# A change to a kernel

A Trainium2 kernel in raw Bass. Each change is traced through the code before it is run; then its result is given, and at the end why.

## The inputs

From the reference program:

~~~python
D_MODEL = 1024
BATCH = 1
SEQ = 512
DEPTH = 2
N_MIXERS = 3
N_HEADS = 8
HEAD_DIM = 128
WIDTH = N_HEADS * HEAD_DIM
ROPE_THETA = 10000.0
NORM_EPS = 1e-6
Q_BLOCK = 128
MOBA_BLOCK = 256
MOBA_TOPK = 3
MOBA_Q_CHUNK = 8
DIFF_SUB_DIM = HEAD_DIM // 2
DIFF_LAMBDA_STD = 0.1
kernel_name = "hybrid_moba_fox_diffattn_gated"
_drawn_inputs = setup_inputs
def setup_inputs(seed: int = 0) -> dict:
    key = jax.random.key(seed)
    ks = jax.random.split(key, 20)
    na, nbl, nc = _layers_of(0), _layers_of(1), _layers_of(2)
    f32 = jnp.float32
    w_in_scale = D_MODEL ** -0.5
    w_out_scale = WIDTH ** -0.5
    def gain(k, shape):
        return 1.0 + 0.02 * jax.random.normal(k, shape, f32)
    return {
        "x": jax.random.normal(ks[0], (BATCH, SEQ, D_MODEL), f32),
        "norm_g": gain(ks[1], (DEPTH, D_MODEL)),
        "w_out": jax.random.normal(ks[2], (DEPTH, WIDTH, D_MODEL), f32) * w_out_scale,
        "a_w_in": jax.random.normal(ks[3], (na, D_MODEL, 4 * WIDTH), f32) * w_in_scale,
        "a_q_norm": gain(ks[4], (na, HEAD_DIM)),
        "a_k_norm": gain(ks[5], (na, HEAD_DIM)),
        "b_w_in": jax.random.normal(ks[6], (nbl, D_MODEL, 4 * WIDTH + N_HEADS), f32) * w_in_scale,
        "b_f_bias": jax.random.uniform(ks[7], (nbl, N_HEADS), f32, minval=1.0, maxval=4.0),
        "b_q_norm": gain(ks[8], (nbl, HEAD_DIM)),
        "b_k_norm": gain(ks[9], (nbl, HEAD_DIM)),
        "c_w_in": jax.random.normal(ks[10], (nc, D_MODEL, 4 * WIDTH), f32) * w_in_scale,
        "c_q_norm": gain(ks[11], (nc, DIFF_SUB_DIM)),
        "c_k_norm": gain(ks[12], (nc, DIFF_SUB_DIM)),
        "c_lambda_q1": DIFF_LAMBDA_STD * jax.random.normal(ks[13], (nc, DIFF_SUB_DIM), f32),
        "c_lambda_k1": DIFF_LAMBDA_STD * jax.random.normal(ks[14], (nc, DIFF_SUB_DIM), f32),
        "c_lambda_q2": DIFF_LAMBDA_STD * jax.random.normal(ks[15], (nc, DIFF_SUB_DIM), f32),
        "c_lambda_k2": DIFF_LAMBDA_STD * jax.random.normal(ks[16], (nc, DIFF_SUB_DIM), f32),
        "c_subln": gain(ks[17], (nc, HEAD_DIM)),
    }
def setup_inputs(seed=0):
    import zlib
    import numpy as np
    out = dict(_drawn_inputs(seed))
    spreads = {}
    factors = {'norm_g': 5.593, 'a_q_norm': 8.0, 'a_k_norm': 8.0, 'b_q_norm': 8.0, 'b_k_norm': 8.0}
    for name, (base, spread) in spreads.items():
        noise = np.random.default_rng([zlib.crc32(name.encode()), seed]).standard_normal(out[name].shape)
        drawn = base * np.exp(spread * noise) if base else spread * noise
        out[name] = __import__('jax').numpy.asarray(drawn.astype(out[name].dtype))
    for name, factor in factors.items():
        out[name] = (out[name] * factor).astype(out[name].dtype)
    return out
~~~

## The kernel

This version passes the check below. Parts that the changes do not touch are left out, as marked.

~~~python
from contextlib import ExitStack
import concourse.bass as bass
import concourse.mybir as mybir
P = 128
SEQ = 512
DM = 1024
HEADS = 8
LAYERS = 2
TILES = SEQ // P
KC = DM // P
CH = 4 * P
OUT_CHUNKS = DM // CH
JOBS = HEADS + OUT_CHUNKS
WARM_UPS = 2
RAW = 4
UNSCALED = 2
EPS = 1e-6
SCALE = float(P) ** -0.5
MASKED = -3.0e38
NO_MIN = 3.0e38
LO_ROW = 32
TRI = sum(P * (t + 1) for t in range(TILES))
F32 = mybir.dt.float32
F32R = mybir.dt.float32r
BF16 = mybir.dt.bfloat16
ALU = mybir.AluOpType
ACT = mybir.ActivationFunctionType
AX = mybir.AxisListType
S_AT = {3: (3, 0), 2: (4, 0), 1: (5, 0), 0: (5, 256)}
T_ORDER = (3, 2, 1, 0)
PT_AT = {0: (3, 0), 1: (4, 0), 2: (5, 0), 3: (5, 256)}
P_COL = {t: sum(P * (u + 1) for u in range(t)) for t in range(TILES)}
PT_COL = {j: sum(SEQ - P * i for i in range(j)) for j in range(TILES)}
PT_GROUPS = ((0,), (1,), (2, 3))
POOL_FIRST = {0: 1, 1: 1, 2: 2, 4: 2, 6: 2}
DVE_FIRST = (3, 5, 7)
NEXT_W = ((3, 4), (5, 6), (7,), ())
QUAD = 32
QUADS = P // QUAD
def build_trunk(nc, x, norm_g, w_out, a_w_in, a_q_norm, a_k_norm, b_w_in, b_f_bias, b_q_norm,
                b_k_norm, rope_cos, rope_sin, out):
    with ExitStack() as ctx:
        def sb(name, shape, dt=F32):
            return ctx.enter_context(nc.sbuf_tensor(name, shape, dt))
        def sem(name):
            return ctx.enter_context(nc.semaphore(name))
        xs = sb("xs", [P, TILES, DM])
        hT_hi = sb("hT_hi", [P, KC, SEQ], F32R)
        hT_lo = sb("hT_lo", [P, KC, SEQ], F32R)
        w_raw = sb("w_raw", [P, RAW, CH])
        w_hi = sb("w_hi", [P, 2, KC, CH], F32R)
        w_lo = sb("w_lo", [P, 2, KC, CH], F32R)
        with nc.sbuf_tensor("first_raw", [P, KC, CH], F32) as first_raw, \
             nc.sbuf_tensor("wf_raw", [P, KC, HEADS], F32) as wf_raw, \
             nc.sbuf_tensor("gains", [P, 2, P], F32) as gains:
            pass
        yT_hi = sb("yT_hi", [P, HEADS, SEQ], F32R)
        yT_lo = sb("yT_lo", [P, HEADS, SEQ], F32R)
        qkn = sb("qkn", [P, TILES, 2, P])
        rot = sb("rot", [P, 2, 2, P])
        v_hi = sb("v_hi", [P, 2, TILES, P], F32R)
        v_lo = sb("v_lo", [P, 2, TILES, P], F32R)
        qkT_hi = sb("qkT_hi", [P, 2, SEQ], F32R)
        qkT_lo = sb("qkT_lo", [P, 2, SEQ], F32R)
# ... lines 65 to 71 left out
        gain_col = sb("gain_col", [P, KC])
        r_row = sb("r_row", [P, UNSCALED * P])
        r_raw = sb("r_raw", [P, UNSCALED])
        eps_raw = sb("eps_raw", [P, UNSCALED, 2])
        strip = sb("strip", [P, SEQ])
        junk = sb("junk", [P, 2, P], BF16)
# ... lines 78 to 90 left out
        banks = ctx.enter_context(nc.psum_tensor("banks", [P, 8, SEQ], F32))
        Z_BANK, Y_BANK, QT_BANK, SPARE_BANK = 2, 3, 6, 6
        GAIN_BANK = 2
        FORGET_BANK = 4
# ... lines 95 to 107 left out
        rawhi_set = sem("rawhi_set")
        rawlo_set = sem("rawlo_set")
        gain_in = [sem(f"gain_in{n}") for n in range(LAYERS)]
        qk_gain_in = sem("qk_gain_in")
# ... lines 112 to 164 left out
        block = ctx.enter_context(nc.Block())
        def wait(eng, s, n):
            if not isinstance(n, int) or n > 0:
                eng.wait_ge(s, n)
        def f32(ap):
            return ap.bitcast(F32)
        def bcast(ap, n):
            return ap.unsqueeze(1).broadcast_to([ap.shape[0], n, ap.shape[1]])
        def qkv_bank(layer, h, t):
            return (0, 1, 3, 4)[t] if layer == 0 and isinstance(h, int) and h == 0 else t % 2
        def raw_chunk(j, k):
            if isinstance(j, int) and j < 2:
                return first_raw[:, k, :] if j == 0 else (w_raw[:, k, :] if k < RAW else first_raw[:, k - RAW, :])
            return w_raw[:, k % RAW, :]
        def turn_bank(layer, t):
            return 3 if layer == 0 and t == 1 else QT_BANK
        def unit_bank(c, t):
            return {(0, 3): SPARE_BANK, (1, 0): SPARE_BANK + 1}.get((c, t), t)
        out_parts = [(unit_bank(c, t), t, slice(c * CH, (c + 1) * CH)) for c in range(OUT_CHUNKS) for t in range(TILES)]
        bank, t, cols = out_parts.pop()
# ... lines 185 to 192 left out
        c_rows = nc.dram_tensor("c_rows", (HEADS, SEQ), F32, kind="Internal").ap()
        def normed(layer, t):
            if t % 2 == 0:
                return qkn[:, :, :, :].rearrange("p a b n -> p (a b n)")
            return probs[:, 0:DM]
        def turned(t, k):
            if t == 0:
                bank, col = (6, 7, 5, 1)[k // 2], k % 2 * P
            else:
                bank, col = turn_bank(0, t) + k // 4, k % 4 * P
            return banks[:, bank, col:col + P]
        r_rows = nc.dram_tensor("r_rows", (P, UNSCALED), F32, kind="Internal").ap()
        def unscaled(layer, t):
            return layer == 0 and t < UNSCALED
        def scaled_count(layer, t):
            return (TILES - UNSCALED + t if layer else t - UNSCALED) + 1
        def heads_loop(eng, layer, first, period, last):
            first(layer)
            period(layer, 0, 0)
            with eng.Fori(0, HEADS // 2 - 1) as i:
                for s in range(2):
                    period(layer, 2 * i + 1 + s, 1 - s)
            last(layer)
        @block.sync
        def _(sp):
            w_in = (a_w_in, b_w_in)
            def load_job(layer, h, src_of, bias=False, ks=range(KC)):
                j = JOBS * layer + h
                for k in ks:
                    sp.wait_ge(wlo_set, KC * j + k - RAW + 1)
                    load_chunk(w_raw[:, k % RAW, :], src_of(k), raw_in[k % RAW])
                    if bias and k == RAW:
                        load_c(h - 1)
            def load_chunk(dst, src, loaded):
                if len(src.shape) == 3:
                    dst = dst.rearrange("p (g n) -> p g n", n=P)
                sp.dma_start(dst, src).then_inc(loaded, 16)
            def load_first(ks):
                for k in ks:
                    load_chunk(first_raw[:, k, :], head_src(0, 0)(k), first_in[k])
            def head_src(layer, h):
                def src(k):
                    rows = w_in[layer][0, k * P:(k + 1) * P, 0:4 * DM].rearrange("p (g n) -> p g n", g=4)
                    return rows[:, :, bass.ds(h * P, P)]
                return src
            def out_src(layer, c):
                return lambda k: w_out[layer, k * P:(k + 1) * P, c * CH:(c + 1) * CH]
            def load_x(t):
                sp.dma_start(xs[:, t, :], x[0, t * P:(t + 1) * P, :]).then_inc(x_in[t], 16)
            def load_second():
                for k in range(RAW):
                    load_chunk(w_raw[:, k, :], head_src(0, 1)(k), raw_in[k])
                sp.wait_ge(wlo_set, 4)
                sp.wait_ge(wlo_odd, 1)
                for k in range(RAW, KC):
                    load_chunk(first_raw[:, k - RAW, :], head_src(0, 1)(k), first_in[k - RAW])
                sp.wait_ge(rawrs_set, UNSCALED)
                sp.dma_start(r_rows, r_raw[:, :]).then_inc(r_stored, 16)
                sp.wait_ge(r_stored, 16)
                sp.dma_start(r_row[:, :], r_rows.rearrange("p t -> (p t)").partition_broadcast(P)).then_inc(r_in, 16)
            def load_tables():
                for m in range(2):
                    sp.dma_start(gains[:, m, :], (a_q_norm, a_k_norm)[m][0].partition_broadcast(P)).then_inc(tables_in, 16)
                sp.dma_start(cos_t[:, :, 1, :], rope_cos.rearrange("(t p) n -> p t n", p=P)).then_inc(tables_in, 16)
                sp.dma_start(sin_t[:, :, 1, :], rope_sin.rearrange("(t p) n -> p t n", p=P)).then_inc(tables_in, 16)
            def load_forget():
                sp.dma_start(wf_raw[:, :, :], b_w_in[0, :, 4 * DM:].rearrange("(k p) n -> p k n", p=P)).then_inc(small_in, 16)
                sp.dma_start(fbias[:, :], b_f_bias[0].rearrange("(h o) -> h o", o=1)).then_inc(small_in, 16)
# ... lines 261 to 273 left out
            def load_c(h):
                wait(sp, bias_set, h)
                sp.dma_start(c_row, c_rows[bass.ds(h, 1), :].rearrange("o n -> (o n)").partition_broadcast(P)).then_inc(c_in, 16)
            for layer in range(LAYERS):
# ... lines 278 to 280 left out
                    sp.wait_ge(f_step, 4)
                    sp.dma_start(c_rows, f_all).then_inc(c_stored, 16)
                    sp.wait_ge(c_stored, 16)
                    load_c(0)
                with sp.Fori(2, HEADS) as h:
                    load_job(layer, h, head_src(layer, h), bias=layer == 1)
                for c in range(OUT_CHUNKS):
                    load_job(layer, HEADS + c, out_src(layer, c), bias=layer == 1 and c == 0)
                if layer + 1 < LAYERS:
                    load_job(layer + 1, 0, head_src(layer + 1, 0), ks=range(RAW))
                    sp.wait_ge(ylo_set, HEADS * (layer + 1))
                    sp.dma_start(gz[:, :, :].rearrange("p a n -> p (a n)"),
                                 norm_g[layer + 1].partition_broadcast(P)).then_inc(gain_in[layer + 1], 16)
                    sp.dma_start(cos_t[:, 0, 0, :], b_q_norm[0].partition_broadcast(P)).then_inc(qk_gain_in, 16)
                    sp.dma_start(cos_t[:, 0, 1, :], b_k_norm[0].partition_broadcast(P)).then_inc(qk_gain_in, 16)
            for n, (_, t, cols) in enumerate(out_parts):
                sp.wait_ge(x_added, TILES * OUT_CHUNKS * (LAYERS - 1) + n + 1)
                sp.dma_start(out[0, t * P:(t + 1) * P, cols], xs[:, t, cols]).then_inc(out_saved, 16)
            sp.wait_ge(out_saved, 16 * len(out_parts))
        @block.tensor
        def _(pe):
            def three(dst, pairs, first, last):
                n = len(pairs)
                for m, ((ah, al), (bh, bl)) in enumerate(pairs):
                    pe.matmul(dst, ah, bh, start=first and m == 0, stop=False)
                    pe.matmul(dst, ah, bl, start=False, stop=False)
                    mm = pe.matmul(dst, al, bh, start=False, stop=last and m == n - 1)
                return mm
            def warm_up():
                for _ in range(WARM_UPS):
                    pe.transpose(banks[:, Y_BANK, 0:P], ident[:, :], ident[:, :])
            def turn_gain():
                pe.wait_ge(gain_in[0], 16)
                pe.transpose(banks[:, GAIN_BANK, 0:KC], gz[0:KC, 0, 0:P], ident[0:KC, 0:KC]).then_inc(gain_turned, 1)
            def turn_hidden(layer, t):
                for half in range(2):
                    turn_half(layer, t, half)
            def turn_half(layer, t, half):
                if unscaled(layer, t):
                    buf = xs[:, t, :]
                    pe.wait_ge(x_half[half] if t == 0 else x_in[t], 16)
                else:
                    buf = normed(layer, t)
                    pe.wait_ge(xn_set, 2 * scaled_count(layer, t) - 1 + half)
                if layer:
                    wait(pe, hTlo_set, 2 * (t - 1) + half + 1 if t else 0)
                    wait(pe, rawlo_set, 0 if t else KC * TILES)
                else:
                    wait(pe, rawlo_set, KC * (t - 2) + 4 * half + 4 if t > 1 else 0)
                for k in range(4):
                    c = half * 4 + k
                    dst = banks[:, turn_bank(layer, t) + half, k * P:(k + 1) * P] if layer else turned(t, c)
                    mm = pe.transpose(dst, buf[:, c * P:(c + 1) * P], ident[:, :])
                mm.then_inc(hT_turned, 1)
            def qkv_part(layer, h, slot, t, ks):
                for k in ks:
                    if isinstance(h, int) and h == 0:
                        if layer == 0:
                            pe.wait_ge(rawlo_set, KC * t + k + 1)
                        elif k % 4 == 0:
                            pe.wait_ge(hTlo_set, 2 * t + k // 4 + 1)
                    mm = three(banks[:, qkv_bank(layer, h, t), 0:3 * P],
                               [((hT_hi[:, k, t * P:(t + 1) * P], hT_lo[:, k, t * P:(t + 1) * P]),
                                 (w_hi[:, slot, k, 0:3 * P], w_lo[:, slot, k, 0:3 * P]))], k == 0, k == KC - 1)
                if k == KC - 1:
                    mm.then_inc(a_done, 1)
            def qkv(layer, h, slot, t):
                a = TILES * (HEADS * layer + h) + t
                wait(pe, qkn_set, a - 1)
                if isinstance(a, int) and a == TILES:
                    for k in range(KC):
                        first_w(1, k)
                        qkv_part(layer, h, slot, t, (k,))
                    return
                if t == 0:
                    pe.wait_ge(wlo_set, KC * (JOBS * layer + h + 1))
                qkv_part(layer, h, slot, t, range(KC))
            def first_w(j, k):
                if k in DVE_FIRST:
                    pe.wait_ge(wlo_odd, len(DVE_FIRST) * j + DVE_FIRST.index(k) + 1)
                else:
                    pe.wait_ge(wlo_set, KC * j + sum(by for n, by in POOL_FIRST.items() if n <= k))
            def zproj(layer, h, slot):
                g = HEADS * layer + h
                wait(pe, gate_set, g)
                mm = three(banks[:, Z_BANK, :],
                           [((w_hi[:, slot, k, 3 * P:], w_lo[:, slot, k, 3 * P:]),
                             (hT_hi[:, k, :], hT_lo[:, k, :])) for k in range(KC)], True, True)
                mm.then_inc(z_done, 1)
            def turn_first_qk():
                pe.wait_ge(qkn_set, TILES)
                for m in range(2):
                    for t in range(TILES):
                        mm = pe.transpose(banks[:, QT_BANK + m, t * P:(t + 1) * P], qkn[:, t, m, :], ident[:, :])
                mm.then_inc(qk_turned, 1)
            def scores(layer, h, s):
                g = HEADS * layer + h
                pe.wait_ge(qkTlo_set, 2 * (g + 1))
                wait(pe, pTlo_set, 3 * g)
                wait(pe, y_gated, g)
                for t in T_ORDER:
                    bank, col = S_AT[t]
# ... lines 383 to 392 left out
            def turn_probs(layer, h):
                g = HEADS * layer + h
                pe.wait_ge(probs_set, TILES * (g + 1))
                for js in PT_GROUPS:
                    for j in js:
                        bank, col = PT_AT[j]
                        for t in range(j, TILES):
                            mm = pe.transpose(banks[:, bank, col + (t - j) * P:col + (t - j + 1) * P],
                                              probs[:, P_COL[t] + j * P:P_COL[t] + (j + 1) * P], ident[:, :])
                    mm.then_inc(p_turned, 1)
# ... lines 403 to 414 left out
            def project(layer, c, t, ks, first, last):
                mm = three(banks[:, unit_bank(c, t), :],
                           [((yT_hi[:, k, t * P:(t + 1) * P], yT_lo[:, k, t * P:(t + 1) * P]),
                             (w_hi[:, c, k, :], w_lo[:, c, k, :])) for k in ks], first, last)
                if last:
                    mm.then_inc(o_done, 1)
            def project_part(bank, t, cols):
                w = slice(cols.start - CH, cols.stop - CH)
                mm = three(banks[:, bank, 0:w.stop - w.start],
                           [((yT_hi[:, k, t * P:(t + 1) * P], yT_lo[:, k, t * P:(t + 1) * P]),
                             (w_hi[:, 1, k, w], w_lo[:, 1, k, w])) for k in range(HEADS)], True, True)
                mm.then_inc(o_done, 1)
            def forget():
                pe.wait_ge(wf_split, 2)
                pe.wait_ge(hTlo_set, 2 * TILES)
                pe.wait_ge(pTlo_set, 3 * HEADS)
                for k in range(KC):
                    pe.matmul(banks[0:LO_ROW + HEADS, FORGET_BANK, :], wf[:, k, :], hT_hi[:, k, :], start=k == 0, stop=False)
                    mm = pe.matmul(banks[0:LO_ROW + HEADS, FORGET_BANK, :], wf[:, k, :], hT_lo[:, k, :],
                                   start=False, stop=k == KC - 1)
                mm.then_inc(f_done, 1)
            def first(layer):
                if layer == 0:
                    pe.wait_ge(consts_set, 1)
                    turn_gain()
                    warm_up()
                    turn_hidden(layer, 0)
                    first_w(0, 0)
                    qkv_part(layer, 0, 0, 0, (0,))
                    turn_hidden(layer, 1)
                    for k in (1, 2):
                        first_w(0, k)
                        qkv_part(layer, 0, 0, 0, (k,))
                    qkv_part(layer, 0, 0, 1, range(3))
                    for k in range(3, KC):
                        if k == 6:
                            turn_hidden(layer, 2)
                        first_w(0, k)
                        qkv_part(layer, 0, 0, 0, (k,))
                        qkv_part(layer, 0, 0, 1, (k,))
                    qkv_part(layer, 0, 0, 2, range(4))
                    turn_hidden(layer, 3)
                    qkv_part(layer, 0, 0, 2, range(4, KC))
                    qkv_part(layer, 0, 0, 3, range(KC))
                else:
                    qkv(layer, 0, 0, 0)
                    turn_hidden(layer, TILES - 1)
                    qkv(layer, 0, 0, 1)
                    forget()
                    qkv(layer, 0, 0, 2)
                    qkv(layer, 0, 0, 3)
                zproj(layer, 0, 0)
                if layer == 0:
                    turn_first_qk()
            def period(layer, h, s):
                qkv(layer, h + 1, 1 - s, 0)
                qkv(layer, h + 1, 1 - s, 1)
                scores(layer, h, s)
                qkv(layer, h + 1, 1 - s, 2)
                qkv(layer, h + 1, 1 - s, 3)
                turn_probs(layer, h)
                zproj(layer, h + 1, 1 - s)
                values(layer, h, s)
            def last(layer):
# ... lines 479 to 504 left out
                for t in range(1, TILES):
                    pe.wait_ge(x_added, u + 1 + t)
                    if layer + 1 == LAYERS and t == TILES - 1:
                        for part in out_parts[-2:]:
                            project_part(*part)
                    else:
                        project(layer, 1, t, range(HEADS), True, True)
                    if layer + 1 < LAYERS:
# ... lines 513 to 516 left out
        def _(act):
            def split_w(layer, h, slot, ks):
                j = JOBS * layer + h
                for k in ks:
                    if k == 0:
                        if isinstance(h, int) and h < 2:
                            wait(act, o_done, TILES * (OUT_CHUNKS * (layer - 1) + h + 1))
                        else:
                            wait(act, z_done, HEADS * layer + h - 1)
                    raw = raw_chunk(j, k)
                    if isinstance(j, int) and j == 0:
                        act.wait_ge(first_in[k], 16)
                    elif isinstance(j, int) and j == 1:
                        act.wait_ge(first_in[k - RAW] if k >= RAW else raw_in[k], 32 if k >= RAW else 16)
                    else:
                        act.wait_ge(raw_in[k % RAW], 16 * (2 * (j - 1) + k // RAW))
                    act.activation(w_hi[:, slot, k, :], raw, ACT.Copy).then_inc(whi_set, 1)
            def square_x(layer, t):
                if layer == 1:
                    act.wait_ge(x_added, TILES * OUT_CHUNKS * layer - TILES + t + 1)
                elif t == 0:
                    for half in range(2):
                        act.wait_ge(x_half[half], 16)
                else:
                    act.wait_ge(x_in[t], 16)
                if unscaled(layer, t):
                    if t == 3:
                        act.wait_ge(rawsq_set, 1)
                    squares = (pT_hi, pT_lo, probs, pT_hi)[t][:, 0:DM]
                    act.activation(squares, xs[:, t, :], ACT.Square, scale=DM ** -0.5,
                                   accum_out=ssx[:, t, 0:1]).then_inc(rawsq_set, 1)
                else:
                    act.activation(hT_hi[:, :, t * P:(t + 1) * P], xs[:, t, :].rearrange("p (k n) -> p k n", k=KC),
                                   ACT.Square, scale=DM ** -0.5, accum_out=ssx[:, t, 0:1]).then_inc(xsq_set, 1)
            def split_hidden(layer, t):
                for half in range(2):
                    split_half(layer, t, half)
# ... lines 554 to 565 left out
            def read_qkv(layer, h, s, t):
                a = TILES * (HEADS * layer + h) + t
                act.wait_ge(a_done, a + 1)
                wait(act, rstd_set, a - 1)
                wait(act, ssq_set, a)
                for m in range(2):
                    sq = act.activation(junk[:, m, :], banks[:, qkv_bank(layer, h, t), m * P:(m + 1) * P],
                                        ACT.Square, scale=SCALE, accum_out=ssq[:, t % 2, m:m + 1])
                sq.then_inc(ssq_set, 1)
                v = banks[:, qkv_bank(layer, h, t), 2 * P:3 * P]
                if unscaled(layer, t):
                    if isinstance(h, int) and h == 0:
                        act.wait_ge(rawrs_set, t + 1)
                    act.activation(v_hi[:, s, t, :], v, ACT.Copy, scale=r_raw[:, t:t + 1]).then_inc(vhi_set, 1)
                else:
                    act.activation(v_hi[:, s, t, :], v, ACT.Copy).then_inc(vhi_set, 1)
            def split_qk(layer, h):
                g = HEADS * layer + h
                for m in range(2):
                    act.wait_ge(qk_turned, g + 1)
                    act.activation(qkT_hi[:, m, :], banks[:, QT_BANK + m, :], ACT.Copy).then_inc(qkThi_set, 1)
            def exps(layer, h):
                g = HEADS * layer + h
                for n, t in enumerate(T_ORDER):
                    part = probs[:, P_COL[t]:P_COL[t] + P * (t + 1)]
                    act.wait_ge(max_set, TILES * g + n + 1)
                    act.activation(part, part, ACT.Exp, bias=negmax[:, t:t + 1], scale=-1.0,
                                   accum_out=rowsum[:, t:t + 1]).then_inc(exp_set, 1)
            def split_probs(layer, h):
                g = HEADS * layer + h
                for n, js in enumerate(PT_GROUPS):
                    w = sum(SEQ - j * P for j in js)
                    c = PT_COL[js[0]]
                    act.wait_ge(p_turned, 3 * g + n + 1)
                    act.activation(pT_hi[:, c:c + w], banks[:, PT_AT[js[0]][0], 0:w], ACT.Copy).then_inc(pThi_set, 1)
            def normalise(layer, h):
                g = HEADS * layer + h
                for n, t in enumerate(T_ORDER):
                    p = probs[:, P_COL[t]:P_COL[t] + P * (t + 1)]
                    act.wait_ge(rinv_set, TILES * g + n + 1)
                    act.activation(p, p, ACT.Copy, scale=rinv[:, t:t + 1]).then_inc(probs_set, 1)
            def split_y(layer, h):
                g = HEADS * layer + h
                act.wait_ge(y_gated, g + 1)
                act.activation(yT_hi[:, bass.ds(h, 1), :].rearrange("p a n -> p (a n)"), gz[:, 1, :],
                               ACT.Copy).then_inc(yhi_set, 1)
            def exp_z(layer, h):
                g = HEADS * layer + h
                act.wait_ge(z_done if layer else zr_set, g + 1)
                wait(act, gate_set, g)
                act.activation(gz[:, 0, :], banks[:, Z_BANK, :], ACT.Exp, scale=-1.0).then_inc(ez_set, 1)
                act.wait_ge(ez_set, g + 1)
                act.activation(gz[:, 0, :], gz[:, 0, :], ACT.Copy, bias=1.0).then_inc(ez1_set, 1)
            def first(layer):
                if layer == 0:
                    act.dma_start(gz[0:KC, 0, 0:P], norm_g[0].rearrange("(k n) -> k n", k=KC)).then_inc(gain_in[0], 16)
                    act.wait_ge(gain_set, 1)
                    split_w(layer, 0, 0, (0,))
                    split_half(layer, 0, 0)
                    split_w(layer, 0, 0, (1,))
                    split_half(layer, 0, 1)
                    split_w(layer, 0, 0, (2,))
                    split_hidden(layer, 1)
                    split_w(layer, 0, 0, (3, 4, 5))
                    square_x(layer, 2)
                    split_w(layer, 0, 0, (6, 7))
                    square_x(layer, 0)
                    square_x(layer, 3)
                    split_hidden(layer, 2)
                    square_x(layer, 1)
                    read_qkv(layer, 0, 0, 0)
                    read_qkv(layer, 0, 0, 1)
                    split_w(layer, 1, 1, (0, 1))
                    split_hidden(layer, 3)
                    split_w(layer, 1, 1, (2, 3, 4))
                    read_qkv(layer, 0, 0, 2)
                    split_w(layer, 1, 1, (5,))
                    read_qkv(layer, 0, 0, 3)
                    act.wait_ge(small_in, 32)
                    act.activation(wf[:, :, 0:HEADS], wf_raw[:, :, :], ACT.Copy).then_inc(wf_split, 1)
                else:
                    read_qkv(layer, 0, 0, 0)
                    split_hidden(layer, TILES - 1)
                    split_w(layer, 1, 1, (0, 1))
                    read_qkv(layer, 0, 0, 1)
                    split_w(layer, 1, 1, (2, 3))
                    act.wait_ge(f_done, 1)
                    act.activation(f_lo, banks[LO_ROW:LO_ROW + HEADS, FORGET_BANK, :], ACT.Copy).then_inc(f_act, 1)
                    act.wait_ge(f_step, 2)
                    act.activation(f_exp, f_exp, ACT.Exp, scale=-1.0).then_inc(f_act, 1)
                    act.wait_ge(f_act, 2)
                    act.activation(f_exp, f_exp, ACT.Ln, bias=1.0).then_inc(f_act, 1)
                    read_qkv(layer, 0, 0, 2)
                    split_w(layer, 1, 1, (4, 5))
                    read_qkv(layer, 0, 0, 3)
                split_w(layer, 1, 1, (6, 7))
                if layer == 1:
                    exp_z(layer, 0)
            def begin(layer, h):
                split_qk(layer, h)
                if not isinstance(h, int) or h > 0:
                    split_y(layer, h - 1)
            def period(layer, h, s):
                if layer == 1:
                    begin(layer, h)
                read_qkv(layer, h + 1, 1 - s, 0)
                if layer == 0:
                    begin(layer, h)
                split_w(layer, h + 2, s, (0,))
                read_qkv(layer, h + 1, 1 - s, 1)
                split_w(layer, h + 2, s, (1,))
                exps(layer, h)
                if layer == 0:
                    exp_z(layer, h)
                split_w(layer, h + 2, s, (2,))
                normalise(layer, h)
                split_w(layer, h + 2, s, (3,))
                read_qkv(layer, h + 1, 1 - s, 2)
                split_w(layer, h + 2, s, (4, 5))
                read_qkv(layer, h + 1, 1 - s, 3)
                split_probs(layer, h)
                split_w(layer, h + 2, s, (6, 7))
                if layer == 1:
                    exp_z(layer, h + 1)
            def last(layer):
# ... lines 691 to 701 left out
                if layer + 1 < LAYERS:
                    split_w(layer + 1, 0, 0, range(RAW - 1))
                    for t in range(TILES):
                        square_x(layer + 1, t)
                        if t >= 1:
                            split_hidden(layer + 1, t - 1)
                        split_w(layer + 1, 0, 0, NEXT_W[t])
            for layer in range(LAYERS):
                heads_loop(act, layer, first, period, last)
        @block.vector
        def _(dve):
            def save_gain():
                dve.wait_ge(gain_turned, 1)
                dve.tensor_copy(gain_col[:, :], banks[:, GAIN_BANK, 0:KC]).then_inc(gain_set, 1)
            def norm_x(layer, t):
                for half in range(2):
                    norm_half(layer, t, half)
            def norm_half(layer, t, half):
                n = TILES * layer + t
                buf = normed(layer, t)
                cols = slice(half * DM // 2, (half + 1) * DM // 2)
                dve.wait_ge(xrs_set, scaled_count(layer, t))
                if layer == 0:
                    dve.tensor_scalar(buf[:, cols], xs[:, t, cols], ssx[:, t, 1:2], None, ALU.mult).then_inc(xn_set, 1)
                    return
                dve.wait_ge(gain_in[layer], 16)
                dve.wait_ge(hT_turned, 2 * (n - 1))
                dve.scalar_tensor_tensor(out=buf[:, cols], in0=xs[:, t, cols], scalar=ssx[:, t, 1:2],
                                         in1=gz[:, half, :], op0=ALU.mult, op1=ALU.mult).then_inc(xn_set, 1)
            def split_hidden(layer, t):
                for half in range(2):
                    split_half(layer, t, half)
            def split_half(layer, t, half):
                if layer == 0:
                    for c in range(4):
                        k = 4 * half + c
                        together = 4 if t else 2
                        if k % together == 0:
                            dve.wait_ge(rawhi_set, KC * t + k + together)
                        dve.scalar_tensor_tensor(out=hT_lo[:, k, t * P:(t + 1) * P],
                                                 in0=turned(t, k),
                                                 scalar=gain_col[:, k:k + 1], in1=f32(hT_hi[:, k, t * P:(t + 1) * P]),
                                                 op0=ALU.mult, op1=ALU.subtract).then_inc(rawlo_set, 1)
                    return
                dve.wait_ge(hThi_set, 2 * t + half + 1)
# ... lines 747 to 750 left out
            def split_first_w(j, ks):
                for k in ks:
                    dve.wait_ge(whi_set, KC * j + k + 1)
                    dve.tensor_tensor(w_lo[:, j, k, :], raw_chunk(j, k), f32(w_hi[:, j, k, :]),
                                      ALU.subtract).then_inc(wlo_odd, 1)
            def scale_gain():
                dve.wait_ge(tables_in, 64)
                dve.tensor_scalar(gains[:, 0, :], gains[:, 0, :], SCALE, None, ALU.mult).then_inc(tables_set, 1)
            def split_v(layer, h, s, t):
                a = TILES * (HEADS * layer + h) + t
                dve.wait_ge(vhi_set, a + 1)
                v = banks[:, qkv_bank(layer, h, t), 2 * P:3 * P]
                if unscaled(layer, t):
                    dve.scalar_tensor_tensor(out=v_lo[:, s, t, :], in0=v, scalar=r_raw[:, t:t + 1], in1=f32(v_hi[:, s, t, :]),
                                             op0=ALU.mult, op1=ALU.subtract).then_inc(vlo_set, 1)
                else:
                    dve.tensor_tensor(v_lo[:, s, t, :], v, f32(v_hi[:, s, t, :]), ALU.subtract).then_inc(vlo_set, 1)
            def scale_z(layer, h):
                if isinstance(h, int) and h == 0:
                    dve.wait_ge(r_in, 16)
                dve.wait_ge(z_done, HEADS * layer + h + 1)
                part = banks[:, Z_BANK, 0:UNSCALED * P].rearrange("p (t n) -> p t n", n=P)
                dve.tensor_tensor(part, part, r_row[:, :].rearrange("p (n t) -> p t n", t=UNSCALED), ALU.mult).then_inc(zr_set, 1)
            def norm_qk(layer, h, t):
                a = TILES * (HEADS * layer + h) + t
                dve.wait_ge(rstd_set, a + 1)
                wait(dve, qkn_set, a - 1)
                if layer == 1:
                    for m in range(2):
# ... lines 780 to 798 left out
            def turn_qk(layer, h):
                g = HEADS * layer + h
                dve.wait_ge(qkn_set, TILES * (g + 1))
                for a in range(QUADS):
                    tokens = qkn[a * QUAD:(a + 1) * QUAD, :, :, :].rearrange("p t m c -> p m t c")
                    for b in range(QUADS):
                        turned = banks[b * QUAD:(b + 1) * QUAD, QT_BANK:QT_BANK + 2, :].rearrange("p m (t c) -> p m t c", t=TILES)
                        at = dve.transpose(turned[:, :, :, a * QUAD:(a + 1) * QUAD], tokens[:, :, :, b * QUAD:(b + 1) * QUAD])
                at.then_inc(qk_turned, 1)
            def split_qk(layer, h):
                g = HEADS * layer + h
                for m in range(2):
                    dve.wait_ge(qkThi_set, 2 * g + m + 1)
                    dve.tensor_tensor(qkT_lo[:, m, :], banks[:, QT_BANK + m, :], f32(qkT_hi[:, m, :]),
                                      ALU.subtract).then_inc(qkTlo_set, 1)
            def maxima(layer, h):
                g = HEADS * layer + h
                if isinstance(g, int) and g == 0:
                    dve.wait_ge(consts_set, 1)
                wait(dve, exp_set, TILES * g)
                wait(dve, p_turned, 3 * g)
                if layer == 1:
                    dve.wait_ge(bias_set, h + 1)
                for n, t in enumerate(T_ORDER):
# ... lines 823 to 827 left out
                    dve.tensor_tensor_reduce(out=probs[:, P_COL[t]:P_COL[t] + w], in0=banks[:, bank, col:col + w],
                                             in1=bias_of[t] if layer else strip[:, SEQ - w:], scale=-1.0,
                                             scalar=NO_MIN, op0=ALU.add, op1=ALU.min,
                                             accum_out=negmax[:, t:t + 1]).then_inc(max_set, 1)
            def invert_sums(layer, h):
                g = HEADS * layer + h
                for n, t in enumerate(T_ORDER):
                    dve.wait_ge(exp_set, TILES * g + n + 1)
                    dve.reciprocal(rinv[:, t:t + 1], rowsum[:, t:t + 1]).then_inc(rinv_set, 1)
            def split_probs(layer, h):
                g = HEADS * layer + h
                for n, js in enumerate(PT_GROUPS):
                    w = sum(SEQ - j * P for j in js)
                    c = PT_COL[js[0]]
                    dve.wait_ge(pThi_set, 3 * g + n + 1)
                    dve.tensor_tensor(pT_lo[:, c:c + w], banks[:, PT_AT[js[0]][0], 0:w], f32(pT_hi[:, c:c + w]),
                                      ALU.subtract).then_inc(pTlo_set, 1)
            def gate_y(layer, h):
                g = HEADS * layer + h
                dve.wait_ge(y_done, g + 1)
                dve.wait_ge(gate_set, g + 1)
                dve.tensor_tensor(gz[:, 1, :], banks[:, Y_BANK, :], gz[:, 1, :], ALU.mult).then_inc(y_gated, 1)
            def low_y(layer, h):
                g = HEADS * layer + h
                dve.wait_ge(yhi_set, g + 1)
                row = bass.ds(h, 1)
                dve.tensor_tensor(yT_lo[:, row, :].rearrange("p a n -> p (a n)"), gz[:, 1, :],
                                  f32(yT_hi[:, row, :].rearrange("p a n -> p (a n)")),
                                  ALU.subtract).then_inc(ylo_set, 1)
            def silu_part(layer, h, n):
                g = HEADS * layer + h
                part = gz[:, 0, n * P:(n + 1) * P]
                if n == 0:
                    dve.wait_ge(ez1_set, 5 * g + 1)
                dve.reciprocal(part, part).then_inc(ez1_set, 1)
                if n == 3:
                    dve.wait_ge(ez1_set, 5 * g + 5)
                    wait(dve, ylo_set, g)
                    dve.tensor_tensor(gz[:, 1, :], banks[:, Z_BANK, :], gz[:, 0, :], ALU.mult).then_inc(gate_set, 1)
            def add_unit(layer, u):
                c, t = divmod(u, TILES)
                n = TILES * OUT_CHUNKS * layer + u
                dve.wait_ge(o_done, n + 1)
                part = xs[:, t, c * CH:(c + 1) * CH]
                dve.tensor_tensor(part, banks[:, unit_bank(c, t), :], part, ALU.add).then_inc(x_added, 1)
            def add_part(n, bank, t, cols):
                dve.wait_ge(o_done, TILES * OUT_CHUNKS * (LAYERS - 1) + n + 1)
                dve.tensor_tensor(xs[:, t, cols], banks[:, bank, 0:cols.stop - cols.start], xs[:, t, cols],
                                  ALU.add).then_inc(x_added, 1)
            def forget_logits():
                dve.wait_ge(f_act, 1)
                dve.scalar_tensor_tensor(out=f_all, in0=banks[0:HEADS, FORGET_BANK, :], scalar=fbias[:, 0:1], in1=f_lo,
                                         op0=ALU.add, op1=ALU.add).then_inc(f_step, 1)
                dve.wait_ge(f_step, 1)
                dve.scalar_tensor_tensor(out=f_exp, in0=f_all, scalar=-1.0, in1=f_all, op0=ALU.mult,
                                         op1=ALU.max).then_inc(f_step, 1)
            def cumulate():
                dve.wait_ge(f_act, 3)
                dve.scalar_tensor_tensor(out=f_lo, in0=f_all, scalar=0.0, in1=f_exp, op0=ALU.min,
                                         op1=ALU.subtract).then_inc(f_step, 1)
                dve.wait_ge(f_step, 3)
                dve.wait_ge(ones_set, 1)
                dve.tensor_tensor_scan(f_all, ones, f_lo, 0.0, ALU.mult, ALU.subtract).then_inc(f_step, 1)
            def first(layer):
                if layer == 0:
                    save_gain()
                    split_hidden(layer, 0)
                    split_hidden(layer, 1)
                    split_first_w(0, (3, 5))
                    norm_x(layer, 2)
                    split_first_w(0, (7,))
                    split_hidden(layer, 2)
                    norm_x(layer, 3)
                    scale_gain()
                    split_v(layer, 0, 0, 0)
                    split_v(layer, 0, 0, 1)
                    split_hidden(layer, 3)
                    dve.wait_ge(tables_set, 2)
                    norm_qk(layer, 0, 0)
                    norm_qk(layer, 0, 1)
                    split_v(layer, 0, 0, 2)
                    norm_qk(layer, 0, 2)
                    split_first_w(1, (3,))
                    split_v(layer, 0, 0, 3)
                    norm_qk(layer, 0, 3)
                    split_first_w(1, (5, 7))
                    dve.wait_ge(wf_split, 1)
                    dve.tensor_tensor(wf[:, :, LO_ROW:LO_ROW + HEADS], wf_raw[:, :, :], f32(wf[:, :, 0:HEADS]),
                                      ALU.subtract).then_inc(wf_split, 1)
                else:
                    dve.wait_ge(qk_gain_in, 32)
                    dve.tensor_scalar(cos_t[:, 0, 0, :], cos_t[:, 0, 0, :], SCALE, None, ALU.mult).then_inc(tables_set, 1)
                    dve.wait_ge(tables_set, 3)
                    split_v(layer, 0, 0, 0)
                    split_hidden(layer, TILES - 1)
                    norm_qk(layer, 0, 0)
                    split_v(layer, 0, 0, 1)
                    norm_qk(layer, 0, 1)
                    forget_logits()
                    cumulate()
                    split_v(layer, 0, 0, 2)
                    norm_qk(layer, 0, 2)
                    split_v(layer, 0, 0, 3)
                    norm_qk(layer, 0, 3)
                    turn_qk(layer, 0)
            def begin(layer, h):
                if not isinstance(h, int) or h > 0:
                    gate_y(layer, h - 1)
                split_qk(layer, h)
            def late_y(layer, h):
                if not isinstance(h, int) or h > 0:
                    low_y(layer, h - 1)
            def period(layer, h, s):
                begin(layer, h)
                split_v(layer, h + 1, 1 - s, 0)
                norm_qk(layer, h + 1, 0)
                maxima(layer, h)
                if layer == 0:
                    scale_z(layer, h)
                split_v(layer, h + 1, 1 - s, 1)
                norm_qk(layer, h + 1, 1)
# ... lines 949 to 958 left out
            def last(layer):
# ... lines 960 to 977 left out
                for u in range(TILES * OUT_CHUNKS):
                    add_unit(layer, u)
                    t = u - TILES
                    if t >= 0:
                        norm_x(layer + 1, t)
                        if t >= 1:
                            split_hidden(layer + 1, t - 1)
            for layer in range(LAYERS):
                heads_loop(dve, layer, first, period, last)
        @block.gpsimd
        def _(pool):
            def split_w(layer, h, slot, ks, by=1):
                j = JOBS * layer + h
                for k in ks:
                    wait(pool, whi_set, KC * j + k + 1)
                    raw = raw_chunk(j, k)
                    pool.tensor_tensor(w_lo[:, slot, k, :], raw, f32(w_hi[:, slot, k, :]),
                                       ALU.subtract).then_inc(wlo_set, by)
            def rstd_x(layer, t):
                n = scaled_count(layer, t)
                squared, added, powered = xsq_set, xms_set, xrs_set
                if unscaled(layer, t):
                    n = t + 1
                    squared, added, powered = rawsq_set, rawms_set, rawrs_set
                pool.wait_ge(squared, n)
                pool.tensor_tensor(msx[:, t:t + 1], ssx[:, t, 0:1], eps[:, 0:1], ALU.add).then_inc(added, 1)
                pool.wait_ge(added, n)
                r = r_raw[:, t:t + 1] if unscaled(layer, t) else ssx[:, t, 1:2]
                pool.tensor_tensor(r, msx[:, t:t + 1], power[:, 0:1], ALU.pow).then_inc(powered, 1)
                if unscaled(layer, t):
                    pool.tensor_tensor(eps_raw[:, t, :], msx[:, t:t + 1].broadcast_to([P, 2]), eps[:, :],
                                       ALU.mult).then_inc(epsraw_set, 1)
            def rstd_qk(layer, h, t):
                a = TILES * (HEADS * layer + h) + t
                pool.wait_ge(ssq_set, a + 1)
                wait(pool, qkn_set, a - 1)
                if isinstance(h, int) and h == 0 and unscaled(layer, t):
                    pool.wait_ge(epsraw_set, t + 1)
                least = eps_raw[:, t, :] if unscaled(layer, t) else eps[:, :]
                pool.tensor_tensor(msq[:, t % 2, :], ssq[:, t % 2, :], least, ALU.add).then_inc(msq_set, 1)
                pool.wait_ge(msq_set, a + 1)
                pool.tensor_tensor(rstd[:, t % 2, :], msq[:, t % 2, :], power[:, :], ALU.pow).then_inc(rstd_set, 1)
            pool.memset(ident[:, :], 0.0)
            pool.memset(strip[:, :], 0.0)
            pool.memset(f32(wf[:, :, :]), 0.0)
            pool.memset(eps[:, :], EPS)
            pool.memset(power[:, :], -0.5).then_inc(const_steps, 1)
            pool.wait_ge(const_steps, 1)
            pool.affine_select(out=ident[:, :], in_=ident[:, :], compare_op=ALU.not_equal, fill=1.0, base=0,
                               pattern=[[-1, P]], channel_multiplier=1)
            pool.affine_select(out=strip[:, SEQ - P:], in_=strip[:, SEQ - P:], compare_op=ALU.is_ge, fill=MASKED, base=0,
                               pattern=[[-1, P]], channel_multiplier=1).then_inc(consts_set, 1)
            pool.wait_ge(consts_set, 1)
            def first(layer):
                if layer == 0:
                    for k, by in POOL_FIRST.items():
                        if k == 6:
                            rstd_x(layer, 2)
                        split_w(layer, 0, 0, (k,), by=by)
                    for t in (0, 3, 1):
                        rstd_x(layer, t)
                    pool.wait_ge(tables_set, 1)
                    half = P // 2
                    for m in range(2):
                        for a in range(2):
                            pool.tensor_tensor(sin_t[:, :, m, a * half:(a + 1) * half],
                                               sin_t[:, :, 1, a * half:(a + 1) * half],
                                               bcast(gains[:, m, (1 - a) * half:(2 - a) * half], TILES), ALU.mult)
                        folded = pool.tensor_tensor(cos_t[:, :, m, :], cos_t[:, :, 1, :],
                                                    bcast(gains[:, m, :], TILES), ALU.mult)
                    folded.then_inc(tables_set, 1)
                    rstd_qk(layer, 0, 0)
                    rstd_qk(layer, 0, 1)
                    split_w(layer, 1, 1, (0,))
                    rstd_qk(layer, 0, 2)
                    for k, by in tuple(POOL_FIRST.items())[1:]:
                        if k == 4:
                            rstd_qk(layer, 0, 3)
                        split_w(layer, 1, 1, (k,), by=by)
                    return
                pool.wait_ge(qkn_set, TILES * HEADS)
                pool.memset(ones, 1.0).then_inc(ones_set, 1)
                rstd_qk(layer, 0, 0)
                for t in range(1, TILES):
                    split_w(layer, 1, 1, (2 * t - 2, 2 * t - 1))
                    rstd_qk(layer, 0, t)
                split_w(layer, 1, 1, (6, 7))
            def mask_bias(h):
                pool.wait_ge(max_set, TILES * (HEADS + h))
                pool.wait_ge(c_in, 16 * (h + 1))
                for t in T_ORDER:
                    w = P * (t + 1)
                    added = pool.tensor_tensor(bias_of[t], c_row[:, 0:w], strip[:, SEQ - w:], ALU.add)
                added.then_inc(bias_set, 1)
            def period(layer, h, s):
                if layer == 1 and not isinstance(h, int):
                    mask_bias(h)
                rstd_qk(layer, h + 1, 0)
                if layer == 1 and isinstance(h, int):
                    mask_bias(h)
                split_w(layer, h + 2, s, (0,))
                rstd_qk(layer, h + 1, 1)
                split_w(layer, h + 2, s, (1, 2, 3))
                rstd_qk(layer, h + 1, 2)
                split_w(layer, h + 2, s, (4, 5))
                rstd_qk(layer, h + 1, 3)
                split_w(layer, h + 2, s, (6, 7))
            def last(layer):
                if layer == 1:
                    mask_bias(HEADS - 1)
                split_w(layer, HEADS + 1, 1, range(KC))
                if layer + 1 < LAYERS:
                    split_w(layer + 1, 0, 0, range(RAW - 1))
                    for t in range(TILES):
                        rstd_x(layer + 1, t)
                        split_w(layer + 1, 0, 0, NEXT_W[t])
            for layer in range(LAYERS):
                heads_loop(pool, layer, first, period, last)
_INS = ["x", "norm_g", "w_out", "a_w_in", "a_q_norm", "a_k_norm", "b_w_in", "b_f_bias", "b_q_norm", "b_k_norm"]
_OUT = ((1, SEQ, DM), "float32")
def rope_constants():
    import numpy as np
    half = P // 2
    inv = 1.0 / np.float32(10000.0) ** (np.arange(0, P, 2, dtype=np.float32) / np.float32(P))
    ang = np.arange(SEQ, dtype=np.float32)[:, None] * inv.astype(np.float32)[None, :]
    cos, sin = np.cos(ang).astype(np.float32), np.sin(ang).astype(np.float32)
    assert cos.shape == (SEQ, half)
    return np.concatenate([cos, cos], 1), np.concatenate([-sin, sin], 1)
def kernel(**inputs):
# ... lines 1107 to 1113 left out
    for name, a in given.items():
        arrays[f"in_{name}_dram"] = a
        args.append(nc.dram_tensor(f"in_{name}_dram", a.shape, mybir.dt.from_np(a.dtype), kind="ExternalInput").ap())
    shape, dtype = _OUT
    args.append(nc.dram_tensor("out_0_dram", shape, mybir.dt.from_np(np.dtype(dtype)), kind="ExternalOutput").ap())
# ... lines 1119 to 1122 left out
~~~

## The check

Each version is built for the chip and then run in the instruction-level simulator with its race detector on. The run must end, and the outputs must be finite and agree with the reference within bounds. A version can fail by a data race, a semaphore race, a deadlock, NaN or inf, wrong values, a read of memory that it has not written, or a refusal by the build. The simulator fills memory that was never written with NaN and refuses most reads of bytes that still belong to an earlier tile.

## Change 1, to the kernel above

~~~diff
--- before.py
+++ after.py
@@ -13,7 +13,7 @@
 JOBS = HEADS + OUT_CHUNKS
 WARM_UPS = 2
 RAW = 4
-UNSCALED = 2
+UNSCALED = 4
 EPS = 1e-6
 SCALE = float(P) ** -0.5
 MASKED = -3.0e38
@@ -627,16 +627,16 @@
                     split_w(layer, 0, 0, (2,))
                     split_hidden(layer, 1)
                     split_w(layer, 0, 0, (3, 4, 5))
-                    square_x(layer, 2)
                     split_w(layer, 0, 0, (6, 7))
+                    split_hidden(layer, 2)
                     square_x(layer, 0)
-                    square_x(layer, 3)
-                    split_hidden(layer, 2)
                     square_x(layer, 1)
                     read_qkv(layer, 0, 0, 0)
                     read_qkv(layer, 0, 0, 1)
+                    split_hidden(layer, 3)
                     split_w(layer, 1, 1, (0, 1))
-                    split_hidden(layer, 3)
+                    for t in (2, 3):
+                        square_x(layer, t)
                     split_w(layer, 1, 1, (2, 3, 4))
                     read_qkv(layer, 0, 0, 2)
                     split_w(layer, 1, 1, (5,))
@@ -894,10 +894,8 @@
                     split_hidden(layer, 0)
                     split_hidden(layer, 1)
                     split_first_w(0, (3, 5))
-                    norm_x(layer, 2)
                     split_first_w(0, (7,))
                     split_hidden(layer, 2)
-                    norm_x(layer, 3)
                     scale_gain()
                     split_v(layer, 0, 0, 0)
                     split_v(layer, 0, 0, 1)
@@ -1031,10 +1029,8 @@
             def first(layer):
                 if layer == 0:
                     for k, by in POOL_FIRST.items():
-                        if k == 6:
-                            rstd_x(layer, 2)
                         split_w(layer, 0, 0, (k,), by=by)
-                    for t in (0, 3, 1):
+                    for t in range(2):
                         rstd_x(layer, t)
                     pool.wait_ge(tables_set, 1)
                     half = P // 2
@@ -1048,6 +1044,8 @@
                     folded.then_inc(tables_set, 1)
                     rstd_qk(layer, 0, 0)
                     rstd_qk(layer, 0, 1)
+                    for t in (2, 3):
+                        rstd_x(layer, t)
                     split_w(layer, 1, 1, (0,))
                     rstd_qk(layer, 0, 2)
                     for k, by in tuple(POOL_FIRST.items())[1:]:
~~~

### Trace

1. Hunks, in order.
- `UNSCALED = 4`: touches `r_row` (2 to 4 blocks of 128 fp32), `r_raw`, `eps_raw`, `r_rows`, `unscaled`, `scaled_count`, `scale_z`, and the SP wait on `rawrs_set`.
- ACT `first`: moves `split_hidden` 2 and 3 and `square_x` 2 and 3; touches `rawsq_set`, `rawhi_set`, `probs`, `pT_hi`, `pT_lo`.
- DVE `first`: removes `norm_x(layer, 2)` and `norm_x(layer, 3)`, and with them layer 0's `xn_set` increments and `xrs_set` waits.
- Pool `first`: `rstd_x` order is now 0, 1, then (after the table fold and two `rstd_qk`) 2, 3.

2. Space and shapes. `r_row` grows by 2*128*4 = 1024 bytes per partition, `r_raw` by 8, `eps_raw` by 16. The total cannot be formed, because lines 65 to 71 and 78 to 90 are left out. In `scale_z`, `part` becomes [P, 4, 128] and covers all 512 columns of bank 2. `r_rows` is flattened as p*4+t, and `"p (n t) -> p t n"` with t=4 reads it back that way. One operand is in PSUM and one in SBUF, which is legal on VectorE. The shapes agree.

3. Layer 1 counts. `scaled_count(1, t)` = 4-4+t+1 = t+1. Layer 0 no longer increments `xsq_set`, `xms_set`, `xrs_set` or `xn_set`. Layer 1 tile 0 then waits for `xn_set` 1 and 2, and tile 3 for 7 and 8, which are exactly the two increments per tile. Nothing is off by the old two tiles.

4. Squares. `rawsq_set` rises in the order 0, 1, 2, 3, and `rstd_x` waits for n = t+1, so each value names its own tile. Tile 2 squares into `probs`, and tile 3 into `pT_hi` after `act.wait_ge(rawsq_set, 1)`, so tile 0's write to `pT_hi` is complete. `epsraw_set` and `rawrs_set` follow Pool's order 0, 1, 2, 3. `read_qkv` of tile 2 waits for `rawrs_set` 3 before it takes `r_raw[:, 2:3]`, and `split_v` follows `vhi_set`. Those scalars are written before use.

5. Where does the source of tiles 2 and 3 change on PE? `unscaled(0, t)` is now true, so `turn_half` takes `buf = xs[:, t, :]` and waits for `x_in[t]` 16. Before, it waited for `xn_set` at `2 * scaled_count(layer, t) - 1 + half`; with `UNSCALED = 2` that gave 1, 2 for tile 2 and 3, 4 for tile 3. `norm_x(3)` stood after `split_hidden(2)` on DVE. The removed wait therefore also told PE that DVE had got past tile 2's low half. What is left is `wait(pe, rawlo_set, KC * (t - 2) + 4 * half + 4 if t > 1 else 0)`.

6. Is that remaining wait enough for tile 2? `turned(2, k)` goes to bank 6 for k 0..3 and bank 7 for k 4..7. Tile 0 held banks 6, 7, 5, 1, two chunks each. Half 0 waits for `rawlo_set` 4 and half 1 for 8. Bank 6's last readers are tile 0 chunks 0 and 1, bank 7's are chunks 2 and 3. DVE's increments 1..4 cover them, and each follows ACT's matching `rawhi_set`. Tile 2 is covered.

7. Is it enough for tile 3? `turn_bank(0, 3)` is `QT_BANK` = 6, so tile 3 uses banks 6 and 7 again, directly over tile 2. The wait is 8+4 = 12 for half 0 and 8+8 = 16 for half 1. Those values name tile 1's chunks, which lie in banks 3 and 4. Tile 2's chunks are increments 17..24, so this wait by itself protects neither half.

8. Do PE's earlier waits fill the gap? PE runs `qkv_part(layer, 0, 0, 2, range(4))` before `turn_hidden(layer, 3)`. With h=0 and layer 0 it waits for `rawlo_set` at 16+k+1, that is 17, 18, 19, 20. Half 0 of tile 3 therefore starts after 20; tile 2 chunks 0..3 are out of bank 6, and their ACT reads came earlier. Half 0 is closed by that loop.

9. Half 1 of tile 3 writes bank 7. Its readers are tile 2 chunks 4..7: ACT's high split, and DVE's `in0=turned(t, k)` with increments 21..24. DVE may begin chunk 4 only after `rawhi_set` 8*2+4+4 = 24. PE has seen `rawlo_set` 20, then `x_in[3]` and a wait for 16 that is already met. Nothing makes PE see 21..24, nor `rawhi_set` 24. The next PE wait that would, `qkv_part(layer, 0, 0, 2, range(4, KC))`, comes after `turn_hidden(layer, 3)`.

10. Could another chain order it? Lines of ACT's `split_half` are left out, but a wait there holds ACT and not PE. All PE waits in `turn_half`, `qkv_part` and `first` are printed. `x_in[3]` comes from SP's load of x, and nothing printed ties that load to tile 2's split. So the write of `banks[:, 7, ...]` by four transposes is unordered with DVE's reads of the same columns, and probably with ACT's. The PSUM page also says that two engines on one bank and quadrant at once raise a collision. Tile 2's chunks 4..7 could be replaced by tile 3's as well.

11. Remaining waits. SP's `load_second` now waits for `rawrs_set` 4. Pool gives 3 and 4 only after `pool.wait_ge(tables_set, 1)`, which needs `tables_in` 64 from `load_tables`. If `load_tables` came after `load_second` on SP, that would be a cycle. The calling lines (among 261 to 273 and 278 to 280) are left out, so this stays open. It would not come before step 9's overlap: PE's tile 3 turn needs neither `rawrs_set` nor the tables.

12. ACT's order otherwise: `split_hidden(2)` needs PE's turn at k == 6, which needs w chunks up to 5 and `rawlo_set` 8, all issued earlier. `split_hidden(3)` follows `read_qkv` of tiles 0 and 1, whose `rawrs_set` 1 and 2 come before the table wait on Pool. `read_qkv` 1 waits for `ssq_set` and `a_done` only. Pool's `rstd_x(2)` waits for `rawsq_set` 3, which follows ACT's `split_hidden(3)`; no cycle appears among the printed lines.

13. Weighing. The unordered pair on PSUM bank 7 holds on every schedule, because no semaphore links tile 2's increments 21..24 to PE's second half of tile 3. A possible SP cycle is only a suspicion over unseen lines, and space only a small growth. The forecast is a data race on bank 7 between PE's tile 3 transposes and the tile 2 low split.

Verdict before the run: it fails with a data race (chance of passing: 6 in 100).

### Result

The version failed with a data race.

~~~text
PsumBankConflict: PSUM bank conflict (core 0): PE WRITE(banks) and the earlier Activation READ(banks) both use PSUM bank 7, partitions 0-31, and nothing orders them: the earlier instruction is Activation instruction #33 and engine PE is only synchronized with Activation instructions through #29.
Prior Instruction I-2438 : ACT Activation out=[dt.float32r@hT_hi_set+3840:[[4096, 128], [1, 128]]] in=[dt.float32@banks_set+3968:[[4096, 128], [1, 128]], 0, dt.float32@gain_col_set+7:[[8, 128], [1, 1]], 0] func=ActivationFunctionType.Copy  update:S[rawhi_set]++1
Current Instruction I-498 :  PE Matmult wait:S[rawlo_set]>=16 out=[dt.float32@banks_set+3584:[[4096, 128], [1, 128]]] in=[dt.float32@ident_set:[[128, 128], [1, 128]], dt.float32@xs_set+3584:[[4096, 128], [1, 128]]] start_tensor_calc=True stop_tensor_calc=True is_transpose=True tile_size=(128, 128) tile_position=(0, 0) 
~~~

## Trying a fix

Step 9's fault: PE I-498 waits only for `rawlo_set` 16 while ACT I-2438 reads bank 7 at +3968, chunk 7 of tile 2. A repair must make `turn_half` wait for 20 and 24; mending its formula leaves tile 2's 4 and 8 unchanged.

~~~diff
--- before.py
+++ after.py
@@ -327,5 +327,5 @@
                     wait(pe, rawlo_set, 0 if t else KC * TILES)
                 else:
-                    wait(pe, rawlo_set, KC * (t - 2) + 4 * half + 4 if t > 1 else 0)
+                    wait(pe, rawlo_set, 2 * KC * (t - 2) + 4 * half + 4 if t > 1 else 0)
                 for k in range(4):
                     c = half * 4 + k
~~~

At 24, DVE has finished tile 2's chunks, and its own wait for `rawhi_set` 24 covers ACT's reads. Those splits need only PE's earlier tile 2 turn, so the longer wait closes no cycle among printed lines. The remaining risk is step 11's: `load_second` waits for `rawrs_set` 4, which Pool gives only after the tables; the order of SP's calls is left out, so a deadlock may show. Passing is the likelier outcome. Chance of passing: 72 in 100.

The patched version passed the check.

The patched version passed, so step 11's suspected deadlock is absent; it was not run on a chip. The patch cures the fault. Moving `turn_hidden(layer, 3)` behind tile 2's last `qkv_part` would also do (not run), since that part waits for `rawlo_set` 24.

"must" is too strict for 20: the earlier wait for 20 in `qkv_part` already covers half 0, so only 24 is new. "need only" omits the weight splits ahead.

## Why change 1 failed

The deciding rule, in the message and on the Trainium skill's PSUM page, is bank by quadrant: disjoint columns do not help. Before the change `norm_x(layer, 3)`, behind `split_hidden(layer, 2)`, protected both halves through `xn_set` 3 and 4.

A chip can be harmed (not run): that page measures error 1004 and wrong reads for a TensorE write against a ScalarE read, and the transposes can overwrite unread tile 2 chunks.

The trace in hindsight. The forecast was right, by the real cause. Step 9 decided it, and the message names the ScalarE pair that step 10 called probable.

Step 12 has two false statements. "`rawlo_set` 8" is too low: before k == 6, `qkv_part` for tile 1 has waited up to 8+5+1 = 14. "`read_qkv` 1 waits for `ssq_set` and `a_done` only" omits `rawrs_set` 2. Neither makes a cycle.

Step 11 rested on left-out lines. The patched version keeps that `rawrs_set` 4 wait, so in the simulator it is no deadlock; the space doubt of step 2 is settled too. Step 10 left `split_half` on ScalarE unseen, rightly as no wait there holds PE.

To carry over. When a change removes a producer stage and its semaphore wait, list what else that wait ordered; here it also protected reuse of PSUM banks, so recount the remaining waits, the engine's earlier ones included, against the tile that last held each bank.
